# A change to a kernel

A Trainium2 kernel in raw Bass. Each change is traced through the code before it is run; then its result is given, and at the end why.

## The inputs

From the reference program:

~~~python
D_MODEL = 2048
BATCH = 1
SEQ = 256
DEPTH = 1
CHUNK = 64
N_META = 16
Q_BLOCK = 128
N_BRANCH = 2
BRANCH_WIDTH = D_MODEL // 2
HD_A = 128
H_A = BRANCH_WIDTH // HD_A
KV_A = H_A // 2
ROT_A = HD_A // 4
H_IDX = D_MODEL // 128
D_IDX = 64
ROT_IDX = D_IDX // 4
TOPK_MAX = 256
DK_B = 128
H_B = BRANCH_WIDTH // DK_B
DV_B = BRANCH_WIDTH // H_B
ROPE_THETA = 500000.0
EPS = 1e-6
SPLIT_SIZES = (H_A * HD_A, KV_A * HD_A, KV_A * HD_A, BRANCH_WIDTH,
               H_IDX * D_IDX, D_IDX, H_IDX,
               H_B * DK_B, H_B * DK_B, H_B * DV_B, BRANCH_WIDTH,
               N_BRANCH * D_MODEL)
N_IN = sum(SPLIT_SIZES)
GRID_W = 64
CTX_LEN = 256
D_MIX = D_MODEL
HEAD_DIM = 128
NA_WIDTH = D_MIX // 2
NA_HEADS = NA_WIDTH // HEAD_DIM
NA_KH = 8
NA_KW = 16
FN_WIDTH = D_MIX // 4
FN_GROUPS = 4
FN_GROUP_DIM = FN_WIDTH // FN_GROUPS
HY_WIDTH = D_MIX - NA_WIDTH - FN_WIDTH
HY_ORDER = 2
HY_BANDS = 16
HY_EMB = 1 + 2 * HY_BANDS
HY_FILTER_HIDDEN = 64
HY_FAST_DECAY = 0.3
def setup_inputs(seed=0):
    out = dict(first_inputs(seed))
    for name, value in second_inputs(seed + 1).items():
        if name != "x":
            out[name + "_2"] = value
    return out
def setup_inputs(seed=0):
    import zlib
    import numpy as np
    out = dict(_drawn_inputs(seed))
    spreads = {}
    factors = {'hgrn_lb_logits': 8.0,
     'norm_g': 4.465,
     'q_norm_g': 8.0,
     'k_norm_g': 8.0,
     'idx_k_norm_g': 8.0,
     'hgrn_out_norm_g': 21.387,
     'norm1_g_2': 39.354,
     'norm2_g_2': 38.294,
     'na_rpb_2': 200.0,
     'hy_conv_b_2': 200.0,
     'hy_b1_2': 8.0,
     'hy_b2_2': 8.0,
     'hy_freq_2': 8.0,
     'hy_bias_2': 37.088,
     'mix_norm_g_2': 200.0,
     'ffn_conv_b_2': 54.655,
     'final_norm_g_2': 20.584}
    for name, (base, spread) in spreads.items():
        noise = np.random.default_rng([zlib.crc32(name.encode()), seed]).standard_normal(out[name].shape)
        drawn = base * np.exp(spread * noise) if base else spread * noise
        out[name] = jnp.asarray(drawn.astype(out[name].dtype))
    for name, factor in factors.items():
        out[name] = (out[name] * factor).astype(out[name].dtype)
    return out
~~~

## The kernel

This version passes the check below. Parts that the changes do not touch are left out, as marked.

~~~python
import concourse.bass as bass
from concourse import mybir
from contextlib import ExitStack
import numpy as np
D = 2048
KT = D // 128
SEQ = 256
META = 16
T = META + SEQ
TOPK = 64
EPS = 1e-6
NEG = -1e30
GONE = -3e38
UC = 256
UW = KT * UC
HW = UW // 2
C_QA, C_KA, C_VA, C_ZA, C_QI, C_KI = 0, 1024, 1536, 2048, 3072, 4096
C_WI, C_QB, C_FB, C_IB, C_ZB, C_G = 4160, 4176, 5200, 6224, 7248, 8272
V_ADAB, V_NG, V_N1 = 0, 96, 112
V_N2, V_C, V_CC, V_HCW, V_HCB, V_MIX = 128, 144, 160, 176, 212, 224
V_QN, V_KN, V_ON, V_LB, V_FCB, V_FCW2 = 240, 241, 242, 243, 259, 303
V_FCW0, V_FCW1, V_END = 347, 391, 435
VEC_TILES = [(0, 128), (128, 112), (240, 107), (347, 88)]
PHASES = [("A", "Tx", 12), ("K", "K", 1), ("B", "Tall", 6), ("C", "N3", 6),
          ("D0", "Tx", 8), ("D1", "Tx", 8), ("D2", "Tx", 8),
          ("E", "BR", 8), ("F", "N2", 8),
          ("G", "T", 4), ("H", "N2", 4), ("I1", "T", 8), ("I2", "T", 8), ("J", "N2", 4), ("O", "N2", 8),
          ("L", "T", 44), ("M0", "DN", 11), ("M1", "DN", 11)]
U0, KIND, NUNITS = {}, {}, 0
UKIND = []
for _n, _k, _c in PHASES:
    U0[_n] = NUNITS
# ... lines 33 to 35 left out
NU = {n: c for n, _, c in PHASES}
DMAS = [3 if k == "K" else 1 for k in UKIND]
LOADS = [sum(DMAS[v] for v in range(u % 2, u + 1, 2)) for u in range(NUNITS)]
FF = 5632
SECTIONS = 6
SH1, SC1, G1, SH2, SC2, G2 = range(SECTIONS)
def evacuated(u, p):
    return (u - p) // 2 + 1 if u >= p else 0
def program(nc, A, out):
    F32, F32R, I32 = mybir.dt.float32, mybir.dt.float32r, mybir.dt.int32
    ACT = mybir.ActivationFunctionType
    ALU = mybir.AluOpType
    AX = mybir.AxisListType.X
    ctx = ExitStack()
    with ctx:
        def sb(name, shape, dt=F32):
            return ctx.enter_context(nc.sbuf_tensor(name, shape, dt))
        sems = {}
        def S(name):
            if name not in sems:
                sems[name] = ctx.enter_context(nc.semaphore(name))
            return sems[name]
# ... lines 58 to 62 left out
        ada = sb("ada", [128, 8192])
# ... lines 64 to 75 left out
        ps = [ctx.enter_context(nc.psum_tensor(f"ps{i}", [128, 512], F32)) for i in range(8)]
        def R(a, *shape):
            n = int(np.prod(shape))
            v = arena[:, a:a + n]
            return v.rearrange("p (a b) -> p a b", a=shape[0]) if len(shape) == 2 else v
        def RA(a, *shape):
            n = int(np.prod(shape))
            v = ada[:, a:a + n]
            return v.rearrange("p (a b) -> p a b", a=shape[0]) if len(shape) == 2 else v
        def rx(v, n):
            return v.rearrange("p (a b) -> p a b", a=n)
# ... lines 87 to 101 left out
        ACC = [0, 0, 0, 1, 0, 1]
# ... lines 103 to 126 left out
        AB = RA(5632, 4, 512)
# ... lines 128 to 131 left out
        U = RA(0, 48, 64)
# ... lines 133 to 141 left out
        cgt = R(15360, 2, 256)
        w_in = A["w_in"].rearrange("l (kt p) n -> p (l kt) n", p=128)
        w_br = A["w_branch"].rearrange("l b (kt p) n -> p (l b kt) n", p=128)
        w_o = A["w_out"].rearrange("l (kt p) n -> p (l kt) n", p=128)
        def wview(kind, buf, h):
            v = buf[:, :].rearrange("p (kt n) -> p kt n", n=UC)
            if kind == "K":
                return v[:, :, 0:128] if h == 0 else v[:, :, 128:144]
            if kind in ("Tx", "Tall", "BR", "T"):
                return v[:, :, 128 * h:128 * h + 128]
            return buf[:, HW * h:HW * h + HW]
        w_ada = A["ada_w_2"].rearrange("l (kt p) n -> p (l kt) n", p=128)
        w_in2 = A["w_in_2"].rearrange("l (kt p) n -> p (l kt) n", p=128)
        w_o2 = A["w_out_2"].rearrange("l (kt p) n -> p (l kt) n", p=128)
        w_up = A["ffn_w_up_2"].rearrange("l (kt p) n -> p (l kt) n", p=128)
        w_dn = A["ffn_w_down_2"].rearrange("l (kt p) n -> p (l kt) n", p=128)
        def sview(kind, buf, h):
            if kind == "K" and h == 1:
                return buf[:, 0:256].rearrange("p (kt n) -> p kt n", n=16)
            if kind in ("Tx", "Tall", "BR", "K", "T"):
                return buf[:, :].rearrange("p (kt n) -> p kt n", n=128)
            return buf[:, :]
        def halfof(base):
            return base // 2
        def units(eng, n, body):
            if n >= 4:
                with eng.Fori(0, n // 2) as j:
                    for i in range(2):
                        body(j * 2, i)
                if n % 2:
                    body(n - 1, 0)
            else:
                for i in range(n):
                    body(0, i)
        def stream(eng, split, name, evac, last=False):
            u0, n = U0[name], NU[name]
            def step(base, i):
                split(u0, base, i + 1, KIND[name])
                evac(base, i)
# ... lines 181 to 187 left out
            else:
                for k in range(m):
                    step(0, k)
            if not last:
                split(u0 + n, 0, 0, UKIND[u0 + n])
            evac(n - 1 - (n - 1) % 2, (n - 1) % 2)
        def wait_evacs(eng, u):
            for p in range(2):
                eng.wait_ge(S(f"gemm_free{p}"), evacuated(u, p))
        NQ = [(projB, 0, T, 1), (projB, T, T, 1), (projB, 2 * T, T, 1), (projB, 3 * T, T, 1), (kiT, 0, T, 3)] + \
             [(projA, 2048 + 512 * i, 512, 2) for i in range(4)] + [(projA, 512 * i, 512, 0) for i in range(4)]
        NNORM = 9
        def rope_of(c):
            buf, a, w, kind = NQ[c]
            chunk = buf[:, a:a + w]
            b = 2 if kind in (0, 3) else 0
            if w == T:
                cs = [rope[:, b + i, :] for i in range(2)]
                sh = chunk
            else:
                cs = [rope[:, b + i, META:T].unsqueeze(1).to_broadcast([128, 2, 256]) for i in range(2)]
                sh = rx(chunk, 2)
            gain = {1: cols[:, V_KN:V_KN + 1], 2: cols[:, V_QN:V_QN + 1], 3: idxk[:, 0:1], 0: None}[kind]
            return chunk, w, sh, cs, gain, perm[:, 1 if kind in (0, 3) else 0, :]
        block = ctx.enter_context(nc.Block())
        @block.sync
        def _(sp):
            sp.dma_start(xin[:, 1:3, :], A["x"].rearrange("b (t p) n -> p (b t) n", p=128)).then_inc(S("x_in"), 16)
            sp.dma_start(xin[0:META, 0, :], A["meta_tokens"]).then_inc(S("x_in"), 16)
            sp.dma_start(ident[:, :], A["k_id"]).then_inc(S("id_in"), 16)
            for name, c0, n in (("norm_g", V_NG, 16), ("q_norm_g", V_QN, 1), ("k_norm_g", V_KN, 1),
                                ("hgrn_out_norm_g", V_ON, 1), ("hgrn_lb_logits", V_LB, 16),
                                ("ada_b_2", V_ADAB, 96), ("norm1_g_2", V_N1, 16), ("norm2_g_2", V_N2, 16),
                                ("c_2", V_C, 16), ("hy_conv_w_2", V_HCW, 36), ("hy_conv_b_2", V_HCB, 12),
                                ("mix_norm_g_2", V_MIX, 16), ("ffn_conv_b_2", V_FCB, 44)):
                a = A[name]
                v = a.rearrange({2: "a (t q) -> (a t) q", 3: "a b (t q) -> (a b t) q"}[len(a.shape)], q=128)
                t, r = [(i, c0 - f) for i, (f, rows) in enumerate(VEC_TILES) if f <= c0 < f + rows][0]
                sp.dma_start(vecs[r:r + n, t, :], v).then_inc(S("vec_in"), 16)
            sp.dma_start(vecs[V_CC - 128:V_CC - 112, 1, :], A["c_ctx_2"].rearrange("(t q) -> t q", q=128)).then_inc(S("vec_in"), 16)
            fcw = A["ffn_conv_w_2"].rearrange("a b (t q) -> (a b) t q", q=128)
            sp.dma_start(vecs[V_FCW2 - 240:V_FCW2 - 196, 2, :], fcw[2]).then_inc(S("vec_in"), 16)
            sp.dma_start(vecs[0:88, 3, :], fcw[0:2].rearrange("a t q -> (a t) q")).then_inc(S("vec_in"), 16)
            for h in range(2):
                sp.dma_start(idxk[64 * h:64 * h + 64, 0:1], A["idx_k_norm_g"].rearrange("a q -> q a")).then_inc(S("idxk_in"), 16)
            def load(src, kind, u0, base, i, c):
                p = (u0 + i) % 2
                if u0 + i >= 2:
                    sp.wait_ge(S("split_lo"), base * 2 + 2 * (u0 + i) - 2)
                dst = raw[p][:, :].rearrange("p (kt n) -> p kt n", n=UC)
                sp.dma_start(dst, src[:, :, bass.ds(c, UC)]).then_inc(S(f"loaded{p}"), 16)
            for name, u, c0 in (("A", 0, C_QI), ("A", 4, C_QA), ("A", 8, C_QB)):
                if u == 0:
                    for i in range(4):
                        load(w_in, "Tx", 0, 0, i, c0 + UC * i)
                    sp.dma_start(perm, A["k_perm"]).then_inc(S("rope_in"), 16)
                    sp.dma_start(rope, A["k_rope"]).then_inc(S("rope_in"), 16)
                else:
                    units(sp, 4, lambda b, i: load(w_in, "Tx", u, b, i, b * UC + (c0 + UC * i)))
            u = U0["K"]
            sp.wait_ge(S("split_lo"), 2 * u - 2)
            kv = raw[u % 2][:, :].rearrange("p (kt n) -> p kt n", n=UC)
            for d, c, n in ((0, C_KI, 64), (64, C_KI, 64), (128, C_WI, 16)):
                sp.dma_start(kv[:, :, d:d + n], w_in[:, :, c:c + n]).then_inc(S(f"loaded{u % 2}"), 16)
            for u, n, c0 in ((U0["B"], 2, C_KA), (U0["B"] + 2, 4, C_FB), (U0["C"], 2, C_VA), (U0["C"] + 2, 4, C_IB)):
                units(sp, n, lambda b, i: load(w_in, "Tx", u, b, i, b * UC + (c0 + UC * i)))
                if u == U0["C"]:
                    adm = RA(0, 2, T)
                    sp.dma_start(adm, A["k_adm"]).then_inc(S("adm_in"), 16)
            def load_ada(sec, kt0, base, i):
                for a in range(2):
                    n0 = 16 * sec + kt0 + 2 * i + a
                    if n0 >= 2:
                        sp.wait_ge(S("ada_acc"), base * 2 + n0)
                    sp.dma_start(ada_slot[a].unsqueeze(1), w_ada[:, bass.ds(base * 2 + (kt0 + 2 * i + a), 1), D * sec:D * sec + D])\
                        .then_inc(S(f"ada_in{a}"), 16)
            for i in range(2):
                load(w_in, "Tx", U0["D0"], 0, i, C_ZA + UC * i)
            sp.wait_ge(S("att_out"), 16)
            sp.dma_start(R(2176, 8 * 128).bitcast(I32), A["k_lvl"]).then_inc(S("hg_in"), 16)
            sp.dma_start(R(3200, T), A["k_rst"]).then_inc(S("hg_in"), 16)
            sp.wait_ge(S("hg_done"), 4)
            for i in range(2):
                load_ada(0, 0, 0, i)
            for i in range(2, 8):
                load(w_in, "Tx", U0["D0"], 0, i, (C_ZA if i < 4 else C_ZB - 4 * UC) + UC * i)
                load_ada(0, 0, 0, i)
            def phase(src, name, c0, sec=None, kt0=0):
                def one(b, i):
                    load(src, "", U0[name], b, i, b * UC + (c0 + UC * i))
                    if sec is not None:
                        load_ada(sec, kt0, b, i)
                units(sp, NU[name], one)
            phase(w_in, "D1", C_G, 1)
            phase(w_in, "D2", C_G + 2048, 2)
            phase(w_br, "E", 0, 3)
            sp.wait_ge(S("y_done"), 4)
            sp.dma_start(x1, A["x"].rearrange("b (t p) n -> p (b t) n", p=128)).then_inc(S("x_again"), 16)
            phase(w_o, "F", 0, 4)
            wait_evacs(sp, U0["E"] + 7)
            sp.dma_start(ctxr, A["ctx_2"].rearrange("b (t p) n -> p (b t) n", p=128)).then_inc(S("ctx_in"), 16)
            phase(w_in2, "G", 1024, 5)
            phase(w_in2, "H", 2048, 5, 8)
            units(sp, 2, lambda b, i: load(w_in2, "", U0["I1"], b, i, b * UC + (3072 + UC * i)))
            sp.wait_ge(S("pl_tp"), 16 * 3)
            def row(v):
                return v.rearrange("a (b n) -> (a b) n", b=1)
            for dst, src in ((kF, A["k_F"]), (kG, A["k_G"]), (w3[0:64, :], A["hy_w3_2"].rearrange("a k n -> (a k) n")),
                             (win, A["k_win"]), (kCS, A["k_CS"]), (kz, A["k_z"]), (kcd, A["k_cd"]),
                             (w12[0:33, 0:64], A["hy_w1_2"].rearrange("a k n -> (a k) n")),
                             (w12[0:64, 64:128], A["hy_w2_2"].rearrange("a k n -> (a k) n")),
                             (small[0:64, 104:105], A["hy_b1_2"].rearrange("a q -> q a")),
                             (small[0:64, 105:106], A["hy_b2_2"].rearrange("a q -> q a")),
                             (small[0:64, 106:107], A["hy_freq_2"].rearrange("a q -> q a"))):
                sp.dma_start(dst, src).then_inc(S("fh_in"), 16)
            units(sp, 6, lambda b, i: load(w_in2, "", U0["I1"] + 2, b, i, b * UC + (3584 + UC * i)))
            for i in range(2):
                load(w_in2, "", U0["I2"], 0, i, UC * i)
            sp.wait_ge(S("hy_tp"), 12)
            sp.dma_start(biasB, A["hy_bias_2"].rearrange("a b n -> (a b) n").partition_broadcast(128)).then_inc(S("bias_in"), 16)
            sp.wait_ge(S("y2_normed"), 4)
            rpb = A["na_rpb_2"]
            for rq in range(2):
                for h in range(8):
                    src = bass.AP(rpb.tensor, h * 465 + (5 - rq) * 31 + 15 - 63, [[1, 64], [31, 6], [1, 64]])
                    sp.dma_start(Uraw[64 * rq:64 * rq + 64, 6 * h:6 * h + 6, :], src).then_inc(S("rpb_in"), 16)
            sp.dma_start(kcol, A["k_col"]).then_inc(S("rpb_in"), 16)
            sp.dma_start(flip, A["k_flip"]).then_inc(S("rpb_in"), 16)
            for i in range(2, 8):
                load(w_in2, "", U0["I2"], 0, i, UC * i)
            phase(w_in2, "J", 2048)
            phase(w_o2, "O", 0)
            def gate_up(b, i):
                load(w_up, "", U0["L"], b, i, b * 128 + (FF * i))
            units(sp, 44, gate_up)
            sp.wait_ge(S("pl_tp"), 16 * 4)
            sp.dma_start(fgb, A["final_norm_g_2"].partition_broadcast(128)).then_inc(S("fg_in"), 16)
            def down(name, c):
                def one(b, i):
                    p = (U0[name] + i) % 2
                    sp.wait_ge(S("split_lo"), b * 2 + 2 * (U0[name] + i) - 2)
                    sp.dma_start(rx(raw[p][:, :], 4), w_dn[:, bass.ds(b * 4 + 4 * i, 4), 1024 * c:1024 * c + 1024])\
                        .then_inc(S(f"loaded{p}"), 16)
                units(sp, 11, one)
            down("M0", 0)
            down("M1", 1)
            for t in range(2):
                sp.wait_ge(S("final"), t + 1)
                sp.dma_start(out.rearrange("b (t p) n -> t p (b n)", p=128)[t], x1[:, t, :]).then_inc(S("out"), 16)
            sp.wait_ge(S("out"), 32)
        @block.gpsimd
        def _(pool):
            nc.gpsimd.memset(mean1[:, :], 1.0 / 128).then_inc(S("mean1_set"), 1)
            pool.wait_ge(S("hg_done"), 4)
            for a in range(2):
                nc.gpsimd.memset(acc[a], 0.0).then_inc(S("acc_zero"), 1)
            for sec in range(4):
                pool.wait_ge(S("ada_red"), sec + 1)
                for a in ((0, 1) if sec < 2 else (ACC[sec],)):
                    nc.gpsimd.memset(acc[a], 0.0).then_inc(S("acc_zero"), 1)
        @block.scalar
        def _(act):
            own_n = {}
            def own(name):
                own_n[name] = own_n.get(name, 0) + 1
                act.wait_ge(S(name), own_n[name])
            n_chain = [0]
            def chain(ins):
                n_chain[0] += 1
                ins.then_inc(S("act_chain"), 1)
                act.wait_ge(S("act_chain"), n_chain[0])
            def hi(u0, base, i, kind):
# ... lines 360 to 364 left out
                for h in range(2):
# ... lines 366 to 369 left out
                    nc.scalar.activation(sview(kind, whi[h], h), wview(kind, raw[p], h), ACT.Copy)\
                        .then_inc(S("split_hi"), 1)
            def rms(k, src, P, n=D, scr=RA(0, D)):
                scr = scr[:, 0:n]
                nc.scalar.activation(scr[0:P, :], src, ACT.Square, accum_out=stat[0:P, k:k + 1]).then_inc(S("act_chain"), 1)
                n_chain[0] += 1
                act.wait_ge(S("act_chain"), n_chain[0])
                nc.scalar.activation(stat[0:P, 20 + k:21 + k], stat[0:P, k:k + 1], ACT.Sqrt,
                                     scale=1.0 / n, bias=epsc[0:P, 0:1]).then_inc(S("rms_root"), 1)
                own("rms_root")
            epsc = small[:, 0:1]
            def planes(s, mul, add, n):
                for kt in range(KT):
                    act.wait_ge(S("pl_tp"), 16 * s + kt + 1)
                    if 16 * s + kt >= 2:
                        act.wait_ge(S("pl_lo"), 16 * s + kt - 1)
                    if add is None:
                        i = nc.scalar.activation(ptmp[:, kt % 2, 0:n], ps[4 + kt % 4][:, 0:n], ACT.Copy, scale=mul(kt))
                    else:
# ... lines 389 to 393 left out
                    own("pl_hi")
            def copy_planes(s, src, ready):
                for q in range(4):
                    ready(q)
                    nc.scalar.activation(phi[:, 4 * q:4 * q + 4, 0:256], rx(src[:, 1024 * q:1024 * q + 1024], 4), ACT.Copy)\
                        .then_inc(S("cp_hi"), 1)
                    own("cp_hi")
            act.wait_ge(S("eps_set"), 1)
            act.wait_ge(S("x_in"), 32)
            for t in range(3):
                rms(t, xin[0:META if t == 0 else 128, t, :], META if t == 0 else 128)
            for t, (c0, n) in enumerate(VEC_TILES):
                act.wait_ge(S("vec_tp"), t + 1)
                i = nc.scalar.activation(cols[:, c0:c0 + n], ps[4 + t][:, 0:n], ACT.Copy)
                i.then_inc(S("cols_set"), 1)
                own("cols_set")
            act.wait_ge(S("cols_set"), 4)
            nc.scalar.activation(silc[:, :], cols[:, V_C:V_C + 32], ACT.Silu).then_inc(S("silc_set"), 1)
            planes(0, lambda kt: cols[:, V_NG + kt:V_NG + kt + 1], None, T)
            def ev_T(dst, name, n, dst0=0):
                def f(base, i):
                    p = (U0[name] + i) % 2
                    for h in range(2):
                        act.wait_ge(S("mm_half"), base * 2 + (2 * (U0[name] + i) + h + 1))
                        c = nc.scalar.activation(dst[:, bass.ds(base * (2 * n) + (dst0 + (2 * i + h) * n), n)],
                                                 ps[2 * p + h][:, 0:n], ACT.Copy)
                    c.then_inc(S(f"gemm_free{p}"), 1)
                return f
            def ev_K(base, i):
                u = U0["K"]
                p = u % 2
                act.wait_ge(S("mm_half"), 2 * u + 1)
                nc.scalar.activation(kiT[:, :], ps[2 * p][:, 0:T], ACT.Copy)
                act.wait_ge(S("mm_half"), 2 * u + 2)
                nc.scalar.activation(wi[:, :, :], rx(ps[2 * p + 1][:, 0:32], 2), ACT.Copy, scale=16 ** -0.5 * 64 ** -0.5)\
                    .then_inc(S(f"gemm_free{p}"), 1)
            def ev_C(base, i):
                p = (U0["C"] + i) % 2
                act.wait_ge(S("mm_half"), base * 2 + (2 * (U0["C"] + i) + 2))
                nc.scalar.activation(projC[0:META, 0, bass.ds(base * UC + UC * i, UC)], ps[4 + p][0:META, 0:UC], ACT.Copy)
                nc.scalar.activation(projC[:, 1, bass.ds(base * UC + UC * i, UC)], ps[2 * p][:, 0:UC], ACT.Copy)
                nc.scalar.activation(projC[:, 2, bass.ds(base * UC + UC * i, UC)], ps[2 * p + 1][:, 0:UC], ACT.Copy)\
                    .then_inc(S(f"gemm_free{p}"), 1)
            hi(0, 0, 0, "Tx")
            act.wait_ge(S("pl_tp"), 16)
            stream(act, hi, "A", ev_T(projA, "A", 256))
            stream(act, hi, "K", ev_K)
            stream(act, hi, "B", ev_T(projB, "B", T))
            stream(act, hi, "C", ev_C)
            wait_evacs(act, U0["D0"] - 1)
            sq = RA(1024, 2, 512)
            rt = RA(2048, 2, 512)
            def square(c):
                chunk, w, *_ = rope_of(c)
                if c >= 2:
                    act.wait_ge(S("nk_mean"), c - 1)
                nc.scalar.activation(sq[:, c % 2, 0:w], chunk, ACT.Square).then_inc(S("nk_sq"), 1)
                own("nk_sq")
# ... lines 452 to 469 left out
            P = RA(3072 + 544, 2, T)
            L = RA(3072, 2, T)
            PT = RA(4224, 2, 384)
# ... lines 473 to 498 left out
            E = R(0, 2048)
# ... lines 500 to 508 left out
            KDT = R(2176, 2, 256)
# ... lines 510 to 527 left out
            act.wait_ge(S("hg_done"), 4)
            for i, ph in enumerate(("D0", "D1", "D2")):
                stream(act, hi, ph, ev_T(gz, ph, 256, 4096 * i))
                wait_evacs(act, U0[ph] + 7)
                z = gz[:, 4096 * i:4096 * i + 4096]
                nc.scalar.activation(z, z, ACT.Silu if i == 0 else ACT.Sigmoid).then_inc(S("gz_act"), 1)
                own("gz_act")
            copy_planes(0, oT, lambda q: act.wait_ge(S("y_done"), q + 1))
            stream(act, hi, "E", lambda base, i: None)
            copy_planes(1, R(4096, 4096), lambda q: (wait_evacs(act, U0["E"] + 7), act.wait_ge(S("mm_half"), 2 * U0["F"])))
            nothing = lambda base, i: None
            stream(act, hi, "F", nothing)
            def ev_N(dst, name, dst0=0):
                def f(base, i):
                    p = (U0[name] + i) % 2
                    act.wait_ge(S("mm_half"), base * 2 + (2 * (U0[name] + i) + 2))
                    for t in range(2):
                        c = nc.scalar.activation(dst[:, t, bass.ds(base * UC + (dst0 + UC * i), UC)], ps[2 * p + t][:, 0:UC], ACT.Copy)
                    c.then_inc(S(f"gemm_free{p}"), 1)
                return f
# ... lines 548 to 550 left out
            act.wait_ge(S("gains_set"), 2)
            planes(1, lambda kt: gains[:, 16 + kt:17 + kt], lambda kt: modC[:, kt:kt + 1], 256)
            stream(act, hi, "G", ev_T(kcT, "G", 256))
            stream(act, hi, "H", ev_N(vc, "H"))
            wait_evacs(act, U0["F"] + 7)
            for t in range(2):
                rms(5 + t, x1[:, t, :], 128, D, scr2)
            planes(2, lambda kt: gains[:, kt:kt + 1], lambda kt: modL[:, kt:kt + 1], 256)
            stream(act, hi, "I1", ev_T(fhT, "I1", 256))
            wait_evacs(act, U0["I1"] + 7)
            for j in range(12):
                if j >= 2:
# ... lines 563 to 588 left out
            def pt2(b):
                act.wait_ge(S("na_tp"), b + 1)
                if b >= 2:
                    act.wait_ge(S("na_pv"), b - 1)
                nc.scalar.activation(PT2[:, b % 2, :], ps[6][:, :], ACT.Copy).then_inc(S("na_pt"), 1)
                own("na_pt")
# ... lines 595 to 606 left out
            def spread(k, dst):
                for q in range(4):
                    act.wait_ge(S("sp_mm"), 16 * k + 4 * q + 4)
                    nc.scalar.activation(dst[:, 512 * q:512 * q + 512], ps[4 + q][:, :], ACT.Copy).then_inc(S("spread"), 1)
                    own("spread")
            spread(0, g1b)
            for t in range(2):
                rms(11 + t, y2a[:, t, :], 128, 1024, RA(7168, 1024))
            planes(3, lambda kt: cols[:, V_MIX + kt:V_MIX + kt + 1], None, 256)
            stream(act, hi, "O", nothing)
            wait_evacs(act, U0["O"] + 7)
            for t in range(2):
                rms(13 + t, x1[:, t, :], 128, D, RA(4096, D))
            planes(4, lambda kt: gains[:, 32 + kt:33 + kt], lambda kt: modL[:, 16 * SH2 + kt:16 * SH2 + kt + 1], 256)
            spread(1, g2b)
            def ev_up(base, i):
# ... lines 623 to 635 left out
            stream(act, hi, "M0", nothing)
            stream(act, hi, "M1", nothing, last=True)
            for t in range(2):
                act.wait_ge(S("x3"), 4 * t + 4)
                rms(15 + t, x1[:, t, :], 128, D, RA(0, D))
        @block.vector
        def _(dve):
            own_n = {}
            def own(name):
                own_n[name] = own_n.get(name, 0) + 1
                dve.wait_ge(S(name), own_n[name])
            n_chain = [0]
            def chain(ins):
                n_chain[0] += 1
                ins.then_inc(S("dve_chain"), 1)
                dve.wait_ge(S("dve_chain"), n_chain[0])
# ... lines 652 to 655 left out
            def lo(u0, base, i, kind):
                p = (u0 + i) % 2
                if kind == "DN":
                    dve.wait_ge(S("dn_hi"), base + (u0 + i - U0["M0"] + 1))
                    v.tensor_tensor(plo[:, 4 * p:4 * p + 4, 0:256], rx(actT[:, bass.ds(base * 1024 + 1024 * i, 1024)], 4),
                                    phi[:, 4 * p:4 * p + 4, 0:256].bitcast(F32), ALU.subtract).then_inc(S("dn_lo"), 1)
                for h in range(2):
                    dve.wait_ge(S("split_hi"), base * 2 + (2 * (u0 + i) + h + 1))
                    v.tensor_tensor(sview(kind, wlo[h], h), wview(kind, raw[p], h),
                                    sview(kind, whi[h], h).bitcast(F32), ALU.subtract).then_inc(S("split_lo"), 1)
            def normed(k, dst, src, P):
                dve.wait_ge(S("rms_root"), k + 1)
                chain(v.reciprocal(stat[0:P, 40 + k:41 + k], stat[0:P, 20 + k:21 + k]))
                v.tensor_scalar(dst, src, stat[0:P, 40 + k:41 + k], None, ALU.mult).then_inc(S("rows_normed"), 1)
                own("rows_normed")
            def planes(s, n):
                for kt in range(KT):
                    dve.wait_ge(S("pl_hi"), 16 * s + kt + 1)
                    v.tensor_tensor(plo[:, kt, 0:n], ptmp[:, kt % 2, 0:n], phi[:, kt, 0:n].bitcast(F32), ALU.subtract)\
                        .then_inc(S("pl_lo"), 1)
                    own("pl_lo")
            def copy_planes(s, src):
                for q in range(4):
                    dve.wait_ge(S("cp_hi"), 4 * s + q + 1)
                    v.tensor_tensor(plo[:, 4 * q:4 * q + 4, 0:256], rx(src[:, 1024 * q:1024 * q + 1024], 4),
                                    phi[:, 4 * q:4 * q + 4, 0:256].bitcast(F32), ALU.subtract).then_inc(S("cp_lo"), 1)
                    own("cp_lo")
# ... lines 683 to 685 left out
            planes(0, T)
            none = lambda base, i: None
            lo(0, 0, 0, "Tx")
            for ph in ("A", "K", "B", "C"):
                stream(dve, lo, ph, none)
            wait_evacs(dve, U0["D0"] - 1)
            dve.wait_ge(S("rope_in"), 32)
            dve.wait_ge(S("idxk_in"), 32)
# ... lines 694 to 696 left out
            def turn(c):
                chunk, w, sh, (cs, sn), gain, _ = rope_of(c)
                dve.wait_ge(S("nk_rot"), c + 1)
                r = rot[:, 0:w] if w == T else rx(rot[:, 0:w], 2)
                p = ps[6 + c % 2][:, 0:w] if w == T else rx(ps[6 + c % 2][:, 0:w], 2)
                chain(v.tensor_tensor(r, p, sn, ALU.mult))
                chain(v.tensor_tensor(sh, sh, cs, ALU.mult))
                v.tensor_tensor(sh, sh, r, ALU.add).then_inc(S("nk_turned"), 1)
                own("nk_turned")
# ... lines 706 to 720 left out
            for qt in range(2):
                for h in range(16):
                    s = qt * 16 + h
                    dve.wait_ge(S("ix_relu"), s + 1)
                    if s >= 1 and h >= 1:
                        dve.wait_ge(S("ix_acc"), s)
                    v.scalar_tensor_tensor(sc, rl[:, s % 2, :], wi[:, qt, h:h + 1], adm[:, qt, :] if h == 0 else sc,
# ... lines 728 to 735 left out
            L = RA(3072, 2, T)
            P = RA(3072 + 544, 2, T)
            scale = 128 ** -0.5
            dve.wait_ge(S("sel"), 2)
            def att_out(a):
                qt, h = a // 8, a % 8
                dve.wait_ge(S("at_pv"), a + 1)
                v.tensor_copy(oT[:, 256 * h + 128 * qt:256 * h + 128 * qt + 128], ps[7][:, 0:128]).then_inc(S("att_out"), 1)
                own("att_out")
            def logits(a):
                dve.wait_ge(S("at_qk"), a + 1)
                if a >= 2:
                    dve.wait_ge(S("at_exp"), a - 1)
                chain(v.scalar_tensor_tensor(L[:, a % 2, :], ps[4 + a % 2][:, 0:T], scale, selb[:, a // 8, :], ALU.mult, ALU.add))
                v.reduce_max(small[:, 8 + a % 2:9 + a % 2], L[:, a % 2, :], AX, negate=True).then_inc(S("at_max"), 1)
                own("at_max")
            def norm_p(a):
                dve.wait_ge(S("at_exp"), a + 1)
                chain(v.reciprocal(small[:, 12:13], small[:, 10 + a % 2:11 + a % 2]))
                v.tensor_scalar(P[:, a % 2, :], P[:, a % 2, :], small[:, 12:13], None, ALU.mult).then_inc(S("at_norm"), 1)
                own("at_norm")
            for a in range(16):
# ... lines 758 to 782 left out
            G = R(0, 8, T)
# ... lines 784 to 796 left out
            E = R(0, 2048)
# ... lines 798 to 829 left out
            KD = RA(2048, 8, 144)
# ... lines 831 to 851 left out
            for g in range(4):
# ... lines 853 to 857 left out
                own("hg_done")
            def ada_step(sec, kt0=0):
                def f(base, i):
                    for a in range(2):
                        n0 = 16 * sec + kt0 + 2 * i + a
                        k = base * 2 + (kt0 + 2 * i + a)
                        dve.wait_ge(S(f"ada_in{a}"), base * 16 + 16 * ((n0 - a) // 2 + 1))
                        dve.wait_ge(S("ada_acc"), base * 2 + (n0 + 1))
                        if sec < 2:
                            v.scalar_tensor_tensor(acc[1], ada_slot[a], silc[:, bass.ds(k + 16, 1)], acc[1], ALU.mult, ALU.add)
                        v.scalar_tensor_tensor(acc[ACC[sec]], ada_slot[a], silc[:, bass.ds(k, 1)], acc[ACC[sec]], ALU.mult, ALU.add)\
                            .then_inc(S("ada_acc"), 1)
                return f
            def both(f, g):
                def r(base, i):
                    f(base, i)
                    g(base, i)
                return r
            ZEROED = [2, 4, 6, 6, 7, 8]
            def modulation(sec):
                dve.wait_ge(S("ada_red"), sec + 1)
                w = slice(16 * sec, 16 * sec + 16)
                if sec < 2:
                    v.tensor_tensor(modC[:, w], ps[5][:, 0:16], cols[:, V_ADAB + 16 * sec:V_ADAB + 16 * sec + 16], ALU.add)
                v.tensor_tensor(modL[:, w], ps[4][:, 0:16], cols[:, V_ADAB + 16 * sec:V_ADAB + 16 * sec + 16], ALU.add)\
                    .then_inc(S("mod_set"), 1)
                own("mod_set")
            dve.wait_ge(S("silc_set"), 1)
            dve.wait_ge(S("acc_zero"), ZEROED[0])
            stream(dve, lo, "D0", ada_step(0))
            modulation(0)
            dve.wait_ge(S("acc_zero"), ZEROED[1])
            stream(dve, lo, "D1", ada_step(1))
            modulation(1)
            v.scalar_tensor_tensor(gains[:, 0:16], modL[:, 16:32], 1.0, cols[:, V_N1:V_N1 + 16], ALU.add, ALU.mult).then_inc(S("gains_set"), 1)
# ... lines 893 to 895 left out
            dve.wait_ge(S("acc_zero"), ZEROED[2])
            stream(dve, lo, "D2", ada_step(2))
            modulation(2)
            dve.wait_ge(S("acc_zero"), ZEROED[3])
# ... lines 900 to 907 left out
            def merge(base, i):
                p = (U0["E"] + i) % 2
                for h in range(2):
                    dve.wait_ge(S("mm_half"), base * 2 + (2 * (U0["E"] + i) + h + 1))
                    ga = gz[:, bass.ds(base * 512 + (4096 + 256 * (2 * i + h)), 256)]
                    gb = gz[:, bass.ds(base * 512 + (8192 + 256 * (2 * i + h)), 256)]
                    v.tensor_tensor(ga, ga, ps[2 * p + h][:, 0:256], ALU.mult)
                    v.tensor_tensor(gb, gb, ps[2 * p + h][:, 256:512], ALU.mult).then_inc(S("gated"), 1)
                    dve.wait_ge(S("gated"), base * 2 + (2 * i + h + 1))
                    m = v.tensor_tensor(ga, ga, gb, ALU.add)
                m.then_inc(S(f"gemm_free{p}"), 1)
# ... lines 919 to 924 left out
            def resid(base, i):
                p = (U0["F"] + i) % 2
                dve.wait_ge(S("mm_half"), base * 2 + (2 * (U0["F"] + i) + 2))
                for t in range(2):
                    c = x1[:, t, bass.ds(base * UC + UC * i, UC)]
                    m = v.tensor_tensor(c, c, ps[2 * p + t][:, 0:UC], ALU.add)
                m.then_inc(S(f"gemm_free{p}"), 1)
            stream(dve, lo, "F", both(resid, ada_step(4)))
# ... lines 933 to 944 left out
            planes(2, 256)
            stream(dve, lo, "I1", none)
            for j in range(12):
                dve.wait_ge(S("cv_mid"), j + 1)
# ... lines 949 to 965 left out
            MAGIC, TWO_PI_HI = 12582912.0, 6.28125
            for i, dst in enumerate((hid0, hid)):
# ... lines 968 to 971 left out
                chain(v.tensor_scalar(n, d, 1 / (2 * np.pi), MAGIC, ALU.mult, ALU.add))
                chain(v.tensor_scalar(n, n, MAGIC, None, ALU.subtract))
                chain(v.scalar_tensor_tensor(d, n, -TWO_PI_HI, d, ALU.mult, ALU.add))
                chain(v.scalar_tensor_tensor(d, n, -(2 * np.pi - TWO_PI_HI), d, ALU.mult, ALU.add))
# ... lines 976 to 978 left out
            for o in range(2):
# ... lines 980 to 997 left out
                for m in range(2):
                    dve.wait_ge(S("zs_mm"), o + 1)
                    C = Ksp[:, 4 if m == 0 else 1, :]
# ... lines 1001 to 1032 left out
            def na_logits(a):
                qt, h = a // 8, a % 8
                dve.wait_ge(S("na_qk"), a + 1)
                if a >= 2:
                    dve.wait_ge(S("na_exp"), a - 1)
                e0 = 6 * h + 2 - 2 * qt
                chain(v.scalar_tensor_tensor(rx(L2[:, a % 2, 0:256], 4), rx(ps[4 + a % 2][:, 0:256], 4), scale, U[:, e0:e0 + 4, :], ALU.mult, ALU.add))
                chain(v.tensor_scalar(L2[:, a % 2, 256:512], ps[4 + a % 2][:, 256:512], scale, None, ALU.mult))
                v.reduce_max(small[:, 8 + a % 2:9 + a % 2], L2[:, a % 2, :], AX, negate=True).then_inc(S("na_max"), 1)
                own("na_max")
            def na_inv(a):
                dve.wait_ge(S("na_exp"), a + 1)
                v.reciprocal(small[:, 12 + a % 2:13 + a % 2], small[:, 10 + a % 2:11 + a % 2]).then_inc(S("na_inv"), 1)
                own("na_inv")
            def na_out(a):
                qt, h = a // 8, a % 8
                dve.wait_ge(S("na_pv"), a + 1)
                v.tensor_scalar(y2a[:, qt, 128 * h:128 * h + 128], ps[7][:, 0:128], small[:, 12 + a % 2:13 + a % 2], None, ALU.mult)\
                    .then_inc(S("na_out"), 1)
                own("na_out")
# ... lines 1053 to 1060 left out
            na_out(15)
            def spread(k, sec):
                for j in range(16):
                    n = 16 * k + j
                    if n >= 2:
                        dve.wait_ge(S("sp_mm"), n - 1)
                    v.tensor_scalar(diag[:, n % 2, :], ident[:, :], modL[:, 16 * sec + j:16 * sec + j + 1], 128.0, ALU.mult, ALU.mult)\
                        .then_inc(S("diag"), 1)
                    own("diag")
# ... lines 1070 to 1074 left out
            def resid2(base, i):
                p = (U0["O"] + i) % 2
                dve.wait_ge(S("mm_half"), base * 2 + (2 * (U0["O"] + i) + 2))
                for t in range(2):
                    v.tensor_tensor(ptmp[:, t, 0:256], ps[2 * p + t][:, 0:UC], g1b[:, bass.ds(base * UC + UC * i, UC)], ALU.mult)\
                        .then_inc(S("gated2"), 1)
                    dve.wait_ge(S("gated2"), base * 2 + (2 * i + t + 1))
                    c = x1[:, t, bass.ds(base * UC + UC * i, UC)]
                    m = v.tensor_tensor(c, c, ptmp[:, t, 0:256], ALU.add)
                m.then_inc(S(f"gemm_free{p}"), 1)
# ... lines 1085 to 1111 left out
            stream(dve, lo, "M0", none)
            stream(dve, lo, "M1", none, last=True)
            dve.wait_ge(S("spread"), 8)
            dve.wait_ge(S("mm_half"), 2 * (U0["M1"] + 11))
# ... lines 1116 to 1130 left out
        def _(pe):
            mm = nc.tensor.matmul
            def unit(kind, c0, u0, base, i, first=False, final=False):
                p = (u0 + i) % 2
                for h in range(2):
                    pe.wait_ge(S("split_lo"), base * 2 + (2 * (u0 + i) + h + 1))
                    if kind == "DN" and h == 0:
                        pe.wait_ge(S("dn_lo"), base + (u0 + i - U0["M0"] + 1))
                    if kind != "DN" and h == 0 and u0 + i >= 2:
                        pe.wait_ge(S(f"gemm_free{p}"), halfof(base) + (u0 + i - p) // 2)
                    if kind in ("Tx", "Tall", "T") or (kind == "K" and h == 0):
                        w = T if kind in ("Tall", "K") else 256
                        cc = slice(0, T) if kind in ("Tall", "K") else slice(c0, c0 + 256)
                        o = ps[2 * p + h][:, 0:w]
                        for kt in range(KT):
# ... lines 1146 to 1158 left out
                    elif kind == "DN":
                        for q in range(2):
                            for t in range(2):
                                for nb in range(2):
                                    o = ps[4 * c0 + 2 * t + nb][:, :]
                                    k = slice(1024 * q + 512 * nb, 1024 * q + 512 * nb + 512)
                                    xh = phi[:, 4 * p + 2 * h + q, 128 * t:128 * t + 128]
                                    xl = plo[:, 4 * p + 2 * h + q, 128 * t:128 * t + 128]
                                    st, en = first and h == 0 and q == 0, final and h == 1 and q == 1
                                    mm(o, xh, whi[h][:, k], start=st, stop=False)
                                    mm(o, xl, whi[h][:, k], start=False, stop=False)
# ... lines 1170 to 1179 left out
                    else:
                        tiles = [(2 * p, slice(c0, c0 + 128)), (2 * p + 1, slice(c0 + 128, c0 + 256))]
                        if kind == "N3":
                            tiles.append((4 + p, slice(0, 128)))
                        for k8 in range(8):
                            kt = 8 * h + k8
                            k = slice(UC * k8, UC * k8 + UC)
                            for b, tt in tiles:
                                o = ps[b][:, 0:UC]
                                mm(o, phi[:, kt, tt], whi[h][:, k], start=kt == 0, stop=False)
                                mm(o, plo[:, kt, tt], whi[h][:, k], start=False, stop=False)
                                l = mm(o, phi[:, kt, tt], wlo[h][:, k], start=False, stop=kt == KT - 1)
                    l.then_inc(S("mm_half"), 1)
            def phase(name, c0):
                units(pe, NU[name], lambda b, i: unit(KIND[name], c0, U0[name], b, i))
            def down(name, c):
                def one(b, i, first=False, final=False):
                    unit("DN", c, U0[name], b, i, first, final)
                one(0, 0, first=True)
                with pe.Fori(0, 4) as j:
                    for i in range(2):
                        one(j * 2, i + 1)
                one(0, 9)
                one(0, 10, final=True)
            def reduce(sec):
                pe.wait_ge(S("ada_acc"), 16 * sec + 17)
                if sec:
                    pe.wait_ge(S("mod_set"), sec)
                for a, b in (((1, 5), (0, 4)) if sec < 2 else ((ACC[sec], 4),)):
                    for j in range(16):
                        l = mm(ps[b][:, j:j + 1], acc[a][:, 128 * j:128 * j + 128], small[:, 1:2], start=True, stop=True)
                l.then_inc(S("ada_red"), 1)
            def planes(s, srcs):
                for kt in range(KT):
                    if kt >= 4:
                        pe.wait_ge(S("pl_tmp"), 16 * s + kt - 3)
                    a = 0
                    for src, n in srcs(kt):
                        l = nc.tensor.transpose(ps[4 + kt % 4][:, a:a + n], src, ident[0:n, 0:n])
                        a += n
                    l.then_inc(S("pl_tp"), 1)
            pe.wait_ge(S("id_in"), 16)
            pe.wait_ge(S("vec_in"), 16 * 16)
            for t, (c0, n) in enumerate(VEC_TILES):
                nc.tensor.transpose(ps[4 + t][:, 0:n], vecs[0:n, t, :], ident[0:n, 0:n]).then_inc(S("vec_tp"), 1)
            pe.wait_ge(S("cols_set"), 4)
            pe.wait_ge(S("rows_normed"), 3)
            planes(0, lambda kt: [(xin[0:n, t, 128 * kt:128 * kt + 128], n) for t, n in ((0, META), (1, 128), (2, 128))])
            pe.wait_ge(S("pl_lo"), 16)
            phase("A", META)
            phase("K", META)
            phase("B", META)
            phase("C", META)
            wait_evacs(pe, U0["D0"] - 1)
            pe.wait_ge(S("rope_in"), 32)
            pe.wait_ge(S("mean1_set"), 1)
            sq = RA(1024, 2, 512)
            def turn(c):
                chunk, w, _, _, _, pm = rope_of(c)
                if c < NNORM:
                    pe.wait_ge(S("nk_normed"), c + 1)
                if c >= 2:
                    pe.wait_ge(S("nk_turned"), c - 1)
                mm(ps[6 + c % 2][:, 0:w], pm, chunk, start=True, stop=True).then_inc(S("nk_rot"), 1)
# ... lines 1244 to 1262 left out
            L = RA(3072, 2, T)
            P = RA(3072 + 544, 2, T)
            PT = RA(4224, 2, 384)
            def qk(a):
                qt, h = a // 8, a % 8
                if a >= 2:
                    pe.wait_ge(S("at_max"), a - 1)
                qa = projA[:, 2048 + 256 * h + 128 * qt:2048 + 256 * h + 128 * qt + 128]
                mm(ps[4 + a % 2][:, 0:T], qa, projB[:, T * (h // 2):T * (h // 2) + T], start=True, stop=True).then_inc(S("at_qk"), 1)
# ... lines 1272 to 1307 left out
            KD = RA(2048, 8, 144)
            KDT = R(2176, 2, 256)
            pe.wait_ge(S("kd"), 1)
            pe.wait_ge(S("lv_sel"), 32)
            def kdt(h):
                if h >= 2:
                    pe.wait_ge(S("kd_t"), h - 1)
                nc.tensor.transpose(ps[4 + h % 2][0:META, 0:128], KD[:, h, 0:META], ident[:, :])
                nc.tensor.transpose(ps[4 + h % 2][:, 128:256], KD[:, h, META:144], ident[:, :]).then_inc(S("kd_tp"), 1)
# ... lines 1317 to 1338 left out
            for g in range(4):
                pe.wait_ge(S("hg_sq"), g + 1)
                mm(ps[4 + g][:, :], mean1[:, :], RA(512 * g, 512), start=True, stop=True).then_inc(S("hg_mean"), 1)
            for sec, ph in enumerate(("D0", "D1", "D2")):
                phase(ph, META)
                reduce(sec)
            pe.wait_ge(S("cp_lo"), 4)
            phase("E", 0)
            reduce(3)
            pe.wait_ge(S("cp_lo"), 8)
            phase("F", 0)
            reduce(4)
            def rows(src):
                return lambda kt: [(src[:, t, 128 * kt:128 * kt + 128], 128) for t in range(2)]
            pe.wait_ge(S("rows_normed"), 5)
            pe.wait_ge(S("mod_set"), 5)
            planes(1, rows(ctxr))
            pe.wait_ge(S("pl_lo"), 32)
            phase("G", 0)
            phase("H", 0)
            reduce(5)
            pe.wait_ge(S("rows_normed"), 7)
            pe.wait_ge(S("mod_set"), 6)
            planes(2, rows(xs1))
            pe.wait_ge(S("pl_lo"), 48)
            phase("I1", 0)
            for j in range(12):
                pe.wait_ge(S("cv_all"), j + 1)
# ... lines 1367 to 1417 left out
            pe.wait_ge(S("hy_out"), 2)
            phase("I2", 0)
            phase("J", 0)
            wait_evacs(pe, U0["O"] - 1)
            def qk2(a):
                qt, h = a // 8, a % 8
                if a >= 2:
                    pe.wait_ge(S("na_max"), a - 1)
                q2 = qkT[:, 256 * h + 128 * qt:256 * h + 128 * qt + 128]
                mm(ps[4 + a % 2][:, 0:256], q2, qkT[:, 2048 + 256 * h:2304 + 256 * h], start=True, stop=True)
                mm(ps[4 + a % 2][:, 256:512], q2, kcT[:, 256 * h:256 * h + 256], start=True, stop=True).then_inc(S("na_qk"), 1)
# ... lines 1429 to 1453 left out
            def spread(k):
                for j in range(16):
                    pe.wait_ge(S("diag"), 16 * k + j + 1)
                    mm(ps[4 + j // 4][:, 128 * (j % 4):128 * (j % 4) + 128], mean1[:, :], diag[:, j % 2, :], start=True, stop=True)\
                        .then_inc(S("sp_mm"), 1)
# ... lines 1459 to 1461 left out
            pe.wait_ge(S("rows_normed"), 13)
            planes(3, lambda kt: [((y2a if kt < 8 else y2fh)[:, t, 128 * (kt % 8):128 * (kt % 8) + 128], 128) for t in range(2)])
            pe.wait_ge(S("pl_lo"), 64)
            phase("O", 0)
            pe.wait_ge(S("rows_normed"), 15)
            planes(4, rows(xs2))
            pe.wait_ge(S("pl_lo"), 80)
            spread(1)
            phase("L", 0)
            wait_evacs(pe, U0["M0"] - 1)
            pe.wait_ge(S("spread"), 8)
            down("M0", 0)
            down("M1", 1)
def constants():
    f = np.float32
    K = {"k_id": np.eye(128, dtype=f)}
# ... lines 1478 to 1489 left out
    for b, rot, offs in ((0, 32, (0,)), (2, 16, (0, 64))):
        inv = np.power(f(500000.0), -np.arange(0, rot, 2, dtype=f) / f(rot)).astype(f)
        ang = (pos[:, None] * inv[None, :]).astype(f)
        c, s = np.cos(ang).T.astype(f), np.sin(ang).T.astype(f)
        for o in offs:
# ... lines 1495 to 1498 left out
    chunk = np.where(np.arange(T) < META, 0, 1 + (np.arange(T) - META) // 64)
    adm = np.where(chunk[None, :] <= chunk[META:, None], f(0), f(NEG)).astype(f)
    K["k_adm"] = np.ascontiguousarray(adm.reshape(2, 128, T).transpose(1, 0, 2))
    s, t = np.arange(128)[:, None], np.arange(128)[None, :]
    lvl = np.zeros((128, 8, 128), np.int32)
    for l in range(7):
# ... lines 1505 to 1510 left out
    K["k_rst"] = rst
    t = np.arange(256)[:, None]
    k = np.arange(256)[None, :]
    c, s = np.cos(2 * np.pi * (t * k % 512) / 512), np.sin(2 * np.pi * (t * k % 512) / 512)
    s[:, 0] = np.cos(np.pi * t[:, 0])
    F = np.concatenate([c, s], 1)
    K["k_F"] = np.ascontiguousarray(F.reshape(2, 128, 512).transpose(1, 0, 2)).astype(f)
    G = 2 * F.T / 512
# ... lines 1519 to 1524 left out
    CS = np.stack([np.cos(d), np.sin(d)]) / np.sqrt(256 * 128)
    K["k_CS"] = np.ascontiguousarray(CS.reshape(4, 128, 256).transpose(1, 0, 2)).astype(f)
    L = 256
    pos = np.arange(L, dtype=f)[:, None]
    tt = pos / f(L - 1)
    bands = np.linspace(1e-4, 15, 16, dtype=f)
# ... lines 1531 to 1537 left out
    deltas = np.linspace(np.log(1e-2) / 1.5, np.log(1e-2) / 0.3, 512, dtype=f)
    w = np.exp(-tt * np.abs(deltas)[None, :]).astype(f)
    K["k_win"] = np.ascontiguousarray(w.reshape(2, 128, 512).transpose(1, 0, 2))
    col = np.arange(64)
    start = np.clip(col - 8, 0, 48)
    ok = (col[None, :] >= start[:, None]) & (col[None, :] < start[:, None] + 16)
    flip = np.zeros((128, 128), f)
    flip[np.arange(128), np.arange(128) // 64 * 64 + 63 - np.arange(128) % 64] = 1
    K["k_flip"] = flip
    K["k_col"] = np.tile(np.where(ok, f(0), f(NEG)), (2, 1)).astype(f)
    return K
_INS = ["x", "meta_tokens", "hgrn_lb_logits", "norm_g", "w_in", "q_norm_g", "k_norm_g", "idx_k_norm_g",
# ... lines 1550 to 1553 left out
def kernel(**inputs):
# ... lines 1555 to 1562 left out
    for n, a in given.items():
        arrays[n + "_dram"] = a
        aps[n] = nc.dram_tensor(n + "_dram", a.shape, _mybir.dt.from_np(a.dtype), kind="ExternalInput").ap()
    o = nc.dram_tensor("out_dram", (1, SEQ, D), _mybir.dt.float32, kind="ExternalOutput").ap()
# ... lines 1567 to 1570 left out
~~~

## The check

Each version is built for the chip and then run in the instruction-level simulator with its race detector on. The run must end, and the outputs must be finite and agree with the reference within bounds. A version can fail by a data race, a semaphore race, a deadlock, NaN or inf, wrong values, a read of memory that it has not written, or a refusal by the build. The simulator fills memory that was never written with NaN and refuses most reads of bytes that still belong to an earlier tile.

## Change 1, to the kernel above

~~~diff
--- before.py
+++ after.py
@@ -257,7 +257,7 @@
             def load_ada(sec, kt0, base, i):
                 for a in range(2):
                     n0 = 16 * sec + kt0 + 2 * i + a
-                    if n0 >= 2:
+                    if n0 >= 2 or (isinstance(base, int) and base > 0):
                         sp.wait_ge(S("ada_acc"), base * 2 + n0)
                     sp.dma_start(ada_slot[a].unsqueeze(1), w_ada[:, bass.ds(base * 2 + (kt0 + 2 * i + a), 1), D * sec:D * sec + D])\
                         .then_inc(S(f"ada_in{a}"), 16)
@@ -267,28 +267,39 @@
             sp.dma_start(R(2176, 8 * 128).bitcast(I32), A["k_lvl"]).then_inc(S("hg_in"), 16)
             sp.dma_start(R(3200, T), A["k_rst"]).then_inc(S("hg_in"), 16)
             sp.wait_ge(S("hg_done"), 4)
-            for i in range(2):
+            for i in range(6):
+                load(w_in, "Tx", U0["D0"], 0, i + 2, (C_ZA if i + 2 < 4 else C_ZB - 4 * UC) + UC * (i + 2))
                 load_ada(0, 0, 0, i)
-            for i in range(2, 8):
-                load(w_in, "Tx", U0["D0"], 0, i, (C_ZA if i < 4 else C_ZB - 4 * UC) + UC * i)
-                load_ada(0, 0, 0, i)
-            def phase(src, name, c0, sec=None, kt0=0):
+            def phase(src, name, c0):
+                units(sp, NU[name], lambda b, i: load(src, "", U0[name], b, i, b * UC + (c0 + UC * i)))
+            def phase_ada(src, name, c0, sec, kt0=0):
+                for i in range(2):
+                    load(src, "", U0[name], 0, i, c0 + UC * i)
+                    load_ada(*last[0], i)
                 def one(b, i):
-                    load(src, "", U0[name], b, i, b * UC + (c0 + UC * i))
-                    if sec is not None:
-                        load_ada(sec, kt0, b, i)
-                units(sp, NU[name], one)
-            phase(w_in, "D1", C_G, 1)
-            phase(w_in, "D2", C_G + 2048, 2)
-            phase(w_br, "E", 0, 3)
+                    load(src, "", U0[name], b, i + 2, b * UC + (c0 + UC * (i + 2)))
+                    load_ada(sec, kt0, b, i)
+                n = NU[name] - 2
+                if n >= 4:
+                    units(sp, n, one)
+                else:
+                    for i in range(n):
+                        one(0, i)
+                last[0] = (sec, kt0, n)
+            last = [(0, 0, 6)]
+            phase_ada(w_in, "D1", C_G, 1)
+            phase_ada(w_in, "D2", C_G + 2048, 2)
+            phase_ada(w_br, "E", 0, 3)
             sp.wait_ge(S("y_done"), 4)
             sp.dma_start(x1, A["x"].rearrange("b (t p) n -> p (b t) n", p=128)).then_inc(S("x_again"), 16)
-            phase(w_o, "F", 0, 4)
+            phase_ada(w_o, "F", 0, 4)
             wait_evacs(sp, U0["E"] + 7)
             sp.dma_start(ctxr, A["ctx_2"].rearrange("b (t p) n -> p (b t) n", p=128)).then_inc(S("ctx_in"), 16)
-            phase(w_in2, "G", 1024, 5)
-            phase(w_in2, "H", 2048, 5, 8)
-            units(sp, 2, lambda b, i: load(w_in2, "", U0["I1"], b, i, b * UC + (3072 + UC * i)))
+            phase_ada(w_in2, "G", 1024, 5)
+            phase_ada(w_in2, "H", 2048, 5, 8)
+            for i in range(2):
+                load(w_in2, "", U0["I1"], 0, i, 3072 + UC * i)
+                load_ada(*last[0], i)
             sp.wait_ge(S("pl_tp"), 16 * 3)
             def row(v):
                 return v.rearrange("a (b n) -> (a b) n", b=1)
~~~

### Trace

1. The hunks in order.
 - `load_ada`: the `ada_acc` wait is now also taken when `base` is a positive Python int. It touches `ada_slot[0..1]`, `ada_in0/1` and `ada_acc`.
 - D0: six trips, each loading unit i+2 and then ada pair i. Units 0 and 1 are still loaded earlier. It touches `raw`, `loaded{p}` and `split_lo`.
 - `phase` loses its ada part. `phase_ada` loads units 0 and 1 of its phase with the two leftover ada pairs of the preceding section part, then the other units with its own pairs.
 - D1, D2, E, F, G and H use `phase_ada`. I1's first two loads become a Python loop carrying the last two ada pairs.
 - The x1 and ctxr DMAs keep their places in the text, but now two ada pairs that used to precede each of them follow it.

2. Are all 96 ada tiles loaded once and in order? D0 gives `load_ada(0,0,0,0..5)`, tiles 0..11. D1 starts with `last[0] = (0,0,6)`, so base is 6: the index `base*2 + (kt0+2*i+a)` gives 12, 13 and then 14, 15. D1's own pairs run through `units(sp, 6, one)`, a `Fori(0,3)` with bases 0, 2, 4 and i = 0, 1, so rows 0..11 of section 1. Then (1,0,6) is stored and D2 loads rows 12..15 of it. D2, E and F repeat this. G has n = 2 and no loop: rows 0..3 of section 5. H begins with (5,0,2), rows 4..7, then its own kt0 = 8 gives rows 8..11, and I1 with (5,8,2) gives rows 12..15. The largest row is 15 of 16. Order and columns `D*sec` match what `ada_step` consumes.

3. Does each slot overwrite wait for its reader? DVE waits `ada_acc >= n+1` before tile n and increments after it, so finishing tile n leaves n+2; `reduce` asking for `16*sec+17` agrees, the initial 1 being in lines left out. Tile n goes into slot n%2 and needs tile n-2 finished, value n. Tile 12 has n0 = 0 in the Python test, so `n0 >= 2` alone would skip the wait. The new clause sees base = 6 and waits for 12+0 = 12. Tile 13 waits 13. A middle one, section 1 with base 4, i = 1, a = 0: n0 = 18, wait 8+18 = 26, tile 26. The last, (5,8,2) with i = 1, a = 1: n0 = 80+8+3 = 91, wait 95, tile 95. In the Fori, where base is not an int, n0 is at least 16 and the wait is always taken.

4. Is `ada_in` still unambiguous? DVE waits `base*16 + 16*((n0-a)//2+1)`. For tile 12 in its loop at base 6 or its equivalent that is 16*7 = 112, and the seventh load on `ada_in0` is tile 12. A second load on one semaphore is issued only after DVE consumed the previous one, so two DMAs never fill one count together. This heeds the Trainium skill's DMA page, which warns about two DMAs in flight sharing a semaphore.

5. Unit loads. In D0, i+2 = 2..7 keeps the column formula (`C_ZA` below 4, otherwise `C_ZB - 4*UC`). In `one`, `load(..., b, i+2, b*UC + (c0+UC*(i+2)))` at b = 4, i = 1 is unit 7, column c0+7*256, wait `8 + 2*(u0+3) - 2 = 2*(u0+7)-2`. Parity is (u0+i)%2 with even b, the same buffer as before. Every unit appears once, in order; `raw` reuse still waits for the split of the unit two earlier, which itself follows the hi copy.

6. Can the new interleaving deadlock? A DVE step k splits unit k+1, then consumes pair k. SP issues unit k+2 and then pair k. Unit k+2 needs the split of unit k, done in step k-1; pair k needs pair k-1 consumed, also in step k-1. First trip: unit D0[2] needs D0[0] split, done at the end of C's stream; pair 0 has no wait. Middle, k = 4: D0[6] needs D0[4] split in step 3; pair 4 needs tiles 6 and 7 from step 3. End: D1[0] needs D0[6] split in step 5, then pair 6 needs pair 5. D1[1] needs D0[7] split in step 6, then pair 7. DVE's last act in D0 is the split of D1[0] and pair 7, both issued by then. Nothing on SP waits for `ada_red` or `mod_set`.

7. Boundaries with another SP wait. After E's pair 5, SP waits `y_done >= 4` while DVE's pairs 6 and 7 of E are not loaded. ACT waits for `y_done` up to 4 in `copy_planes(0, ...)` before it streams E, and E[7]'s load already needed the split of E[5], which needs E[5]'s hi. So the wait is met without pairs 6 and 7. After F, `wait_evacs(sp, U0["E"]+7)` needs E's merges; E's last pairs were issued with F[0] and F[1], earlier on SP. In H, n = 4: I1[0] needs H[2] split in step 1, I1[1] needs H[3] split in step 2, and pair 3 follows. `pl_tp >= 48` comes after all ada loads, so `reduce(5)` can be fed. The body of `stream` is partly left out; the printed `step` and tail give this order.

8. Does x1's DMA now land on live data? Formerly pair 7's wait put it behind E step 6; now only pair 5's wait (step 4) and E[7]'s (split of E[5], step 4) stand before it, plus `y_done`. The declaration of x1 is left out. Reads of `gz` columns by `merge` run through step 7, which the older order did not cover either, so step 6 was no complete guard for such an overlap. The printed guard is `y_done` 4. `copy_planes(0)` on ACT and DVE precedes the split of E[5], so it also stays ordered. No printed line shows a new overlap.

9. ctxr: it still follows all E evacuations by the explicit wait. The planes taken from `R(4096, 4096)` are read by ACT before it streams F, and F[7]'s load wait (split of F[5]) puts those reads earlier. What is no longer ordered is F steps 5 and 6, whose printed accesses include x1, phi/plo, weights, ada slots, `acc` and `silc`; `resid` on x1 needs x1 apart from ctxr in any case, since F step 7 was never ordered.

10. Do the late ada pairs meet a new tenant of the slots? Their DVE readers stand at the same program places, and any DVE, PE or Pool successor ordered behind those reads is ordered behind the writes through `ada_in`. SP's own DMAs into the constants (`kF` and the rest) wait `pl_tp >= 48`, after `reduce(5)`. The slot addresses are left out; no printed write enters between.

11. Build matters. `last` is a list bound before the first call, and `load_ada(*last[0], i)` gives four arguments. The remaining calls to `phase` pass three. `bass.ds` with an int start was already used with base 0. No tensor is added.

12. Weighing: tile order, wait values and the wait graph all close. The riskiest new access is the write of tile 12 into slot 0 with n0 = 0, closed by `isinstance(base, int) and base > 0` leading to a wait for 12. The residual doubt is the earlier x1 and ctxr DMAs with hidden placements, guarded by `y_done` and `wait_evacs`. The forecast is a pass.

Verdict before the run: it passes the check (chance of passing: 90 in 100).

### Result

The version passed the check.

## Why change 1 passed

A near version failed with a data race:

~~~text
RaceCondition: Single-core race (core 0)
WRITE(ada) without proper synchronization with prior op READ(ada) which is DVE instruction #436, but this WRITE is only synchronized with DVE instructions through #434. The current op is SDMA packets on HWDGE queue of SP (qSPDynamicHW) engines 0,1,2,3,4,5,6,7,8,9,10,11,12,13,14,15 (#74 on engine 0).
[cut]
~~~

From that version to this one:

~~~diff
--- before.py
+++ after.py
@@ -258,5 +258,5 @@
                 for a in range(2):
                     n0 = 16 * sec + kt0 + 2 * i + a
-                    if n0 >= 2:
+                    if n0 >= 2 or (isinstance(base, int) and base > 0):
                         sp.wait_ge(S("ada_acc"), base * 2 + n0)
                     sp.dma_start(ada_slot[a].unsqueeze(1), w_ada[:, bass.ds(base * 2 + (kt0 + 2 * i + a), 1), D * sec:D * sec + D])\
~~~

The risk sits where D1 takes over section 0's leftovers. `load_ada(*last[0], i)` becomes `load_ada(0, 0, 6, i)`, so at i = 0 `n0` is 0 and 1, while the tiles are 12 and 13. The slots still belong to tiles 10 and 11, which `n0 >= 2` takes for the first use. The clause `isinstance(base, int) and base > 0` forces `sp.wait_ge(S("ada_acc"), base * 2 + n0)`, with values 12 and 13. `ada_acc` reaches 12 only when DVE has finished tile 10, because finishing tile n leaves n+2.

The near version lacks only that clause. Before tile 12 its SP queue had waited, through D1's first `load`, for the split of D0[6]. DVE issues that split just before it reads tile 10. This fits a WRITE(ada) by SP "only synchronized with DVE instructions through #434" against a READ(ada) at #436. The message does not name the tiles; the pair is likely tile 12's DMA against tile 10's last `scalar_tensor_tensor`. The rule comes from the code and the message: a DMA by SP that overwrites a slot read by DVE needs a wait that covers its last reader. Later sections have `n0` of at least 16, so the old test already made them wait.

The trace in hindsight. The forecast was right. Step 3 decided it: it found that tile 12 has `n0` = 0 and that the new clause yields a wait for 12. Recounts agree: waits of 12 and 13 at the first handover, 26 for tile 26, 95 for tile 95, and 112 on `ada_in0` for the seventh load. The wait graph in steps 6 and 7 also holds. Step 6 already contains the near version's surviving order: D1[0] needs only D0[6]'s split, in step 5 ahead of pair 5. Step 3 rests on the initial 1 of `ada_acc`, and steps 8 to 10 on the placements of x1, ctxr and the slots, all of which stand in left-out lines. The pass settles those doubts for the simulator's check, not for the chip.

To carry over. When leftover loads move to another phase with a non-zero starting base, check that a first-use test such as `n0 >= 2` looks at the full tile number rather than the part without the base. Otherwise the wait for the slot's last reader is skipped.
